# A change to a kernel

A Trainium2 kernel in Tile for eight cores. Each change is traced through the code before it is run; then its result is given, and at the end why.

## The inputs

From the reference program:

~~~python
D_MODEL = 1024
BATCH = 1
SEQ = 2048
DEPTH = 1
N_META = 16
ATT_HEADS = 16
HEAD_DIM = 64
ATT_WIDTH = ATT_HEADS * HEAD_DIM
POOL_WINDOWS = (2, 4, 8, 16)
POOL_GROUPS = len(POOL_WINDOWS)
POOL_WIDTH = D_MODEL
POOL_GROUP_WIDTH = POOL_WIDTH // POOL_GROUPS
MIX_WIDTH = ATT_WIDTH + POOL_WIDTH
Q_BLOCK = 128
LN_EPS = 1e-5
DEEPNORM_ALPHA = (2.0 * DEPTH) ** 0.25
DEEPNORM_BETA = (8.0 * DEPTH) ** -0.25
SPLITS = (ATT_WIDTH, 2 * ATT_WIDTH, 3 * ATT_WIDTH, 3 * ATT_WIDTH + ATT_HEADS,
          4 * ATT_WIDTH + ATT_HEADS, 4 * ATT_WIDTH + ATT_HEADS + POOL_WIDTH)
IN_COLS = 4 * ATT_WIDTH + ATT_HEADS + 2 * POOL_WIDTH
kernel_name = 'hybrid_fox_pool_deepnorm_layer'
_drawn_inputs = setup_float32
def setup_float32(seed: int = 0) -> dict:
    key = jax.random.key(0)
    ks = jax.random.split(key, 13)
    f32 = jnp.float32
    x = jax.random.normal(ks[0], (BATCH, SEQ, D_MODEL), f32)
    meta_tokens = jax.random.normal(ks[1], (N_META, D_MODEL), f32)
    ln_in_g = 1.0 + 0.02 * jax.random.normal(ks[2], (D_MODEL,), f32)
    ln_in_b = 0.02 * jax.random.normal(ks[3], (D_MODEL,), f32)
    w_in = jax.random.normal(ks[4], (DEPTH, D_MODEL, IN_COLS), f32) * D_MODEL ** -0.5
    b_forget = (jnp.linspace(1.0, 6.0, ATT_HEADS, dtype=f32)[None, :]
                + 0.1 * jax.random.normal(ks[5], (DEPTH, ATT_HEADS), f32))
    w_pool = jax.random.normal(ks[6], (DEPTH, POOL_GROUPS, POOL_GROUP_WIDTH, POOL_GROUP_WIDTH), f32) * POOL_GROUP_WIDTH ** -0.5
    pool_scale = 1.0 + 0.1 * jax.random.normal(ks[7], (DEPTH, POOL_WIDTH), f32)
    w_out = jax.random.normal(ks[8], (DEPTH, MIX_WIDTH, D_MODEL), f32) * (MIX_WIDTH ** -0.5 * DEEPNORM_BETA)
    ln_g = 1.0 + 0.02 * jax.random.normal(ks[9], (DEPTH, D_MODEL), f32)
    ln_b = 0.02 * jax.random.normal(ks[10], (DEPTH, D_MODEL), f32)
    return {'x': x, 'meta_tokens': meta_tokens, 'ln_in_g': ln_in_g, 'ln_in_b': ln_in_b,
            'w_in': w_in, 'b_forget': b_forget, 'w_pool': w_pool, 'pool_scale': pool_scale,
            'w_out': w_out, 'ln_g': ln_g, 'ln_b': ln_b}
def setup_float32(seed=0):
    import zlib
    import numpy as np
    out = dict(_drawn_inputs(seed))
    spreads = {}
    factors = {'meta_tokens': 8.0,
     'ln_in_g': 2.731,
     'ln_in_b': 2.931,
     'pool_scale': 3.182,
     'ln_g': 2.85,
     'ln_b': 2.921}
    for name, (base, spread) in spreads.items():
        noise = np.random.default_rng([zlib.crc32(name.encode()), seed]).standard_normal(out[name].shape)
        drawn = base * np.exp(spread * noise) if base else spread * noise
        out[name] = __import__('jax').numpy.asarray(drawn.astype(out[name].dtype))
    for name, factor in factors.items():
        out[name] = (out[name] * factor).astype(out[name].dtype)
    return out
def setup_inputs():
    return {k: jnp.asarray(v).astype(jnp.bfloat16) for k, v in setup_float32(0).items()}
~~~

## The kernel

This version passes the check below. Parts that the changes do not touch are left out, as marked.

~~~python
import numpy as np
import ml_dtypes
import concourse.bass as bass
import concourse.tile as tile
from concourse import mybir
from contextlib import ExitStack
BF = mybir.dt.bfloat16
F32 = mybir.dt.float32
AF = mybir.ActivationFunctionType
OP = mybir.AluOpType
D = 1024
SAFE = 4096.0
CAP = 74.0
KD = 8
NB = 4
EPS = 1e-5
ALPHA = 2.0 ** 0.25
GROUPS = [list(range(8))]
CQ, CK, CG, CP, CV, CF, CU = 0, 128, 256, 384, 512, 640, 642
NW = 770
VW = 66
def input_shard_spec():
    ab = ("core_a", "core_b")
    abh = ("core_a", "core_b", "hbm")
    return {
        "w_pool": (None, ab, None, "hbm"),
        "pool_scale": (None, abh),
        "b_forget": (None, abh),
    }
def _consts():
    k = np.arange(128)[:, None]
    i = np.arange(128)[None, :]
    ident = (k == i).astype(np.float32)
    le8 = 8.0 * (k <= i)
    gt = (k > i).astype(np.float32)
    cb = np.concatenate([ident, le8, gt], 1).astype(ml_dtypes.bfloat16)
    pair = 0.5 * ((k % 64) == (i % 64))
    diff = 0.5 * (k == i) - 0.5 * (k == (i + 64) % 128)
    quad = 0.25 * ((k % 32) == (i % 32))
    cf = np.concatenate([k <= i, np.ones((128, 128)), pair, diff, quad], 1)
    bands = []
    for core in range(8):
        w = 2 << (core // 2)
        main = ((i - k >= 0) & (i - k < w)) / w - ident
        t = np.arange(16)[None, :]
        prev = (t + 128 - k < w) / w
        meta = ((t + 16 - k < w) & (k < 16)) / w
        bands.append(np.concatenate([main, prev, meta], 1))
    return cb, cf.astype(np.float32), np.stack(bands).astype(ml_dtypes.bfloat16)
def kernel(tc, ins, outs):
    nc = tc.nc
    out = outs[0]
    x, meta = ins["x"], ins["meta_tokens"]
    w_in = ins["w_in"][0].rearrange("(k p) c -> p k c", p=128)
    w_out = ins["w_out"][0].rearrange("(k p) c -> p k c", p=128)
    cb_np, cf_np, band_np = _consts()
    cb_d = nc.inline_tensor(cb_np, name="cbt")
    cf_d = nc.inline_tensor(cf_np, name="cft")
    band_d = nc.inline_tensor(band_np, name="bandt")
    pid_s = nc.sync.partition_id()
    pid_a = nc.scalar.partition_id()
    V, S, G, T = nc.vector, nc.scalar, nc.gpsimd, nc.tensor
    with ExitStack() as es:
        pool = lambda name, bufs=1: es.enter_context(tc.sbuf_pool(name=name, bufs=bufs))
        one = pool("one")
        reg = pool("reg")
        sm = pool("sm", 3)
        ptp = pool("ptp", 19)
        wk = pool("wk", 2)
        psS = es.enter_context(tc.psum_pool(name="psS", bufs=2))
        psG = es.enter_context(tc.psum_pool(name="psG", bufs=2))
        psO = es.enter_context(tc.psum_pool(name="psO", bufs=2))
        def sb(name, shape, dt=BF):
            return one.tile(shape, dt, name=name)
        hT = [sb(f"hT{b}", [128, 8, KD, 64]) for b in range(NB)]
        recv = [sb(f"recv{b}", [128, 8, 2, 64]) for b in range(NB - 1)]
        recvP3 = sb("recvP3", [128, 8, 2, 32])
        recvA3 = [sb(f"recvA3{i}", [128, 8, 32]) for i in range(2)]
        flags = sb("flags", [128, 8, 2])
        shared = [flags[:]] + [t[:] for t in hT + recv + [recvP3] + recvA3]
        cc = es.enter_context(tc.collective(replica_groups=GROUPS, shared_outs=shared, sems=26))
        sems = list(cc.sems)
        def bcast(dst, src, **pat):
            sem = sems.pop(0)
            return sem, cc.remote_dma_broadcast_einops(dst, src, remote_sem=sem, **pat)
        def arrive(tok, dst):
            cc.wait_inc(tok[0], tok[1], acquire=[dst])
        ld, lda = nc.sync.dma_start, nc.scalar.dma_start
        cf = sb("cf", [128, 640], F32)
        lda(out=cf[:, 256:512], in_=cf_d[:, 256:512])
        le_f, ones_f, pair_f, diff_f, quad_f = (cf[:, 128 * i:128 * i + 128] for i in range(5))
        cb = sb("cb", [128, 384])
        lda(out=cb[:], in_=cb_d[:, :])
        ident, le8, gt = cb[:, 0:128], cb[:, 128:256], cb[:, 256:384]
        xo = sb("xo", [128, NB, 512])
        xsrc = x[0, :, :].rearrange("(g r t) d -> r t g d", g=NB, r=8)
        for h in range(2):
            ld(out=xo[64 * h:64 * h + 64, 0, :], in_=x[0, bass.ds(pid_s * 64, 64), 512 * h:512 * h + 512])
        raw = reg.tile([128, KD, CU], BF, name="raw", offset=0)
        rawu = reg.tile([128, KD, 256], BF, name="rawu", offset=10272)
        ld(out=rawu[:], in_=w_in[:, :, bass.ds((pid_s // 2) * 256 + 4112, 256)])
        lng = sb("lng", [128, KD])
        lnb = sb("lnb", [128, KD])
        lda(out=lng[:], in_=ins["ln_in_g"].rearrange("(k p) -> p k", p=128))
        wpool = sb("wpool", [128, 2, 128])
        ld(out=wpool[:], in_=ins["w_pool"][0, 0].rearrange("(c p) e -> p c e", p=128))
        for h in range(2):
            ld(out=xo[64 * h:64 * h + 64, 1:NB, :],
               in_=xsrc[bass.ds(pid_s, 1), :, 1:NB, 512 * h:512 * h + 512].rearrange("o t g d -> (o t) g d"))
        lda(out=raw[:, :, CV:CV + 128], in_=w_in[:, :, bass.ds(pid_a * 128 + 2048, 128)])
        lda(out=lnb[:], in_=ins["ln_in_b"].rearrange("(k p) -> p k", p=128))
        lda(out=raw[:, :, CF:CF + 2], in_=w_in[:, :, bass.ds(pid_a * 2 + 3072, 2)])
        xm = reg.tile([16, D], BF, name="xm", offset=24608)
        ld(out=xm[:], in_=meta[:, :])
        bfo = sb("bfo", [128, 2])
        ld(out=bfo[:], in_=ins["b_forget"][0:1, :].partition_broadcast(128).rearrange("p o c -> p (o c)"))
        vec = {}
        g2q, b2q = sb("g2q", [128, 256]), sb("b2q", [128, 256])
        res3 = sb("res3", [128, 2, 256])
        band = sb("band", [128, 160])
        psc = sb("psc", [128, 1])
        def load_kq():
            ld(out=raw[:, :, CK:CK + 128], in_=w_in[:, :, bass.ds(pid_s * 128 + 1024, 128)])
            ld(out=raw[:, :, CQ:CQ + 128], in_=w_in[:, :, bass.ds(pid_s * 128, 128)])
        def load_rest():
            ld(out=raw[:, :, CG:CG + 128], in_=w_in[:, :, bass.ds(pid_s * 128 + 3088, 128)])
            ld(out=raw[:, :, CP:CP + 128], in_=w_in[:, :, bass.ds(pid_s * 128 + 5136, 128)])
            ld(out=cf[:, 0:256], in_=cf_d[:, 0:256])
            ld(out=cf[:, 512:640], in_=cf_d[:, 512:640])
            ld(out=band[:], in_=band_d[bass.ds(pid_s, 1), :, :].rearrange("o p c -> (o p) c"))
            ld(out=psc[:], in_=ins["pool_scale"][0].rearrange("(p o) -> p o", o=1))
            for nm, src in (("g1", ins["ln_in_g"][:]), ("b1", ins["ln_in_b"][:]), ("g2", ins["ln_g"][0]), ("b2", ins["ln_b"][0])):
                vec[nm] = sb(nm, [128, 512])
                for h in range(2):
                    ld(out=vec[nm][64 * h:64 * h + 64, :], in_=src[512 * h:512 * h + 512].partition_broadcast(64))
            t3 = sb("t3", [128, 2, 512])
            vec["x3"] = t3[:, 0, :].rearrange("p (s f) -> p s f", s=2)
            vec["g1q"], vec["b1q"] = t3[:, 1, 0:256], t3[:, 1, 256:512]
            vec["g2q"], vec["b2q"] = g2q[:], b2q[:]
            x3 = x[0, 1536:2048, :].rearrange("(s r i) d -> r i s d", s=2, r=8)
            for c in range(4):
                ld(out=vec["x3"][32 * c:32 * c + 32, :, :],
                   in_=x3[bass.ds(pid_s, 1), :, :, 256 * c:256 * c + 256].rearrange("o i s d -> (o i) s d"))
                for nm, src in (("g1q", ins["ln_in_g"][:]), ("b1q", ins["ln_in_b"][:]), ("g2q", ins["ln_g"][0]), ("b2q", ins["ln_b"][0])):
                    ld(out=vec[nm][32 * c:32 * c + 32, :], in_=src[256 * c:256 * c + 256].partition_broadcast(32))
        wo = {}
        def load_wo():
            for q in (2, 3, 0, 1):
                w = reg.tile([128, 4, D], BF, name=f"wo{q}", offset=8192 * q)
                if q > 1:
                    G.memset(w[0:1, 0, 0:8], 0.0)
                nc.sync.dma_start(out=w[:], in_=w_out[:, 4 * q:4 * q + 4, :])
                for i in range(4):
                    wo[4 * q + i] = w[:, i, :]
        mhalf = sb("mhalf", [128, 1], F32)
        V.memset(mhalf[:], -0.5)
        def half_stats(srcs):
            return stats_b(stats_a(srcs))
        def stats_a(srcs):
            n = len(srcs)
            st = sm.tile([128, 3, 6], F32, name="st")
            mv = sm.tile([128, 3, 2], F32, name="mv")
            for i, src in enumerate(srcs):
                V.bn_stats(out=st[:, i, :], in_=src)
                V.bn_aggr(out=mv[:, i, :], in_=st[:, i:i + 1, :])
            return n, mv
        def stats_b(a, ps=(psG, "g")):
            n, mv = a
            pm = ps[0].tile([128, 3, 3], F32, name=ps[1])
            T.matmul(pm[:, 0:2, :n], pair_f, mv[:, :n, :].rearrange("p n s -> p s n"), start=True, stop=True)
            T.matmul(pm[:, 2, :n], diff_f, mv[:, :n, 0], start=True, stop=True)
            dm = sm.tile([128, 3], F32, name="dmn")
            V.tensor_copy(dm[:, :n], pm[:, 2, :n])
            V.tensor_tensor(dm[:, :n], dm[:, :n], pm[:, 2, :n], op=OP.mult)
            var = sm.tile([128, 3], F32, name="var")
            V.scalar_tensor_tensor(var[:, :n], dm[:, :n], EPS, pm[:, 1, :n], op0=OP.add, op1=OP.add)
            mean = sm.tile([128, 3], F32, name="mean", bufs=4)
            V.tensor_copy(mean[:, :n], pm[:, 0, :n])
            rr = sm.tile([128, 3], F32, name="rr", bufs=4)
            G.tensor_tensor(rr[:, :n], var[:, :n], mhalf[:, 0:1].broadcast_to([128, n]), op=OP.pow)
            return [(mean[:, i:i + 1], rr[:, i:i + 1]) for i in range(n)]
        own = {}
        def own_n(g, mr):
            own[g] = mr
            z = ptp.tile([128, 2, 512], BF, name="pt")[:, 0, :]
            V.tensor_scalar(z, xo[:, g, :], mr[0], mr[1], op0=OP.subtract, op1=OP.mult)
            return z
        def own_z(g, z):
            pt = psO.tile([128, 4, 128], BF, name="o")
            for c in range(4):
                T.transpose(pt[:, c, :], z[:, c * 128:(c + 1) * 128], ident)
            ht = reg.tile([128, 2, 4, 64], BF, name=f"hto{g}", offset=28704 + 1024 * g)
            V.tensor_copy(ht[:], pt[:].rearrange("p c (h t) -> p h c t", h=2))
            hsem[g] = bcast(hT[g][:].rearrange("p r k t -> p r (k t)"), ht[:].rearrange("p h c t -> p (h c t)"),
                            repeat="R p f -> S p R f")
        hsem = {}
        res, ends, fins = {}, {}, {}
        def residual(g):
            mean, rr = own[g]
            res[g] = sb(f"res{g}", [128, 512])
            t = wk.tile([128, 512], F32, name="r")
            V.scalar_tensor_tensor(t[:], xo[:, g, :], mean, vec["g1"][:], op0=OP.subtract, op1=OP.mult)
            V.scalar_tensor_tensor(res[g][:], t[:], rr, vec["b1"][:], op0=OP.mult, op1=OP.add)
        def quad_a(src, step=lambda: None):
            st = sm.tile([128, 6], F32, name="st4")
            mv = sm.tile([128, 2], F32, name="mv4")
            V.bn_stats(out=st[:], in_=src)
            step()
            V.bn_aggr(out=mv[:], in_=st[:])
            step()
            V.scalar_tensor_tensor(mv[:, 1:2], mv[:, 0:1], mv[:, 0:1], mv[:, 1:2], op0=OP.mult, op1=OP.add)
            step()
            return mv
        def quad_b(mv, step=lambda: None):
            pm = psO.tile([128, 2], F32, name="o")
            T.matmul(pm[:], quad_f, mv[:], start=True, stop=True)
            step()
            mean = sm.tile([128, 2], F32, name="mean4", bufs=2)
            V.tensor_copy(mean[:], pm[:])
            step()
            var = sm.tile([128, 1], F32, name="var4")
            V.scalar_tensor_tensor(var[:], mean[:, 0:1], mean[:, 0:1], mean[:, 1:2], op0=OP.mult, op1=OP.subtract)
            V.tensor_scalar(var[:], var[:], -1.0, EPS, op0=OP.mult, op1=OP.add)
            rr = sm.tile([128, 1], F32, name="rr4")
            G.tensor_tensor(rr[:], var[:], mhalf[:], op=OP.pow)
            return mean[:, 0:1], rr[:]
        def residual3a():
            ends["x"] = [quad_a(vec["x3"][:, i, :]) for i in range(2)]
        def residual3b():
            for i, mv in enumerate(ends["x"]):
                mean, rr = quad_b(mv)
                t = wk.tile([128, 512], F32, name="r")[:, 0:256]
                V.scalar_tensor_tensor(t, vec["x3"][:, i, :], mean, vec["g1q"], op0=OP.subtract, op1=OP.mult)
                V.tensor_scalar(t, t, rr, ALPHA, op0=OP.mult, op1=OP.mult)
                V.scalar_tensor_tensor(res3[:, i, :], vec["b1q"], ALPHA, t, op0=OP.mult, op1=OP.add)
        lngf = sb("lngf", [128, KD], F32)
        lnb8 = reg.tile([128, KD, 128], BF, name="lnb8", offset=22560)
        wg = sb("wg", [128, KD, NW])
        ug = reg.tile([128, KD, 256], BF, name="ug", offset=14368)
        ugT = reg.tile([128, 2, D], BF, name="ugT", offset=18464)
        def fold(eng, dst, src, c0, n, ks=range(KD)):
            for k in ks:
                if eng is S:
                    S.mul(dst[:, k, c0:c0 + n], src[:, k, c0:c0 + n], lngf[:, k:k + 1])
                else:
                    eng.tensor_scalar(dst[:, k, c0:c0 + n], src[:, k, c0:c0 + n], lngf[:, k:k + 1], None, op0=OP.mult)
        def ufoldT():
            for c in range(2):
                pt = psG.tile([128, 1024], BF, name="g")
                for k in range(KD):
                    T.transpose(pt[:, k * 128:(k + 1) * 128], ug[:, k, c * 128:(c + 1) * 128], ident)
                S.copy(ugT[:, c, :], pt[:]) if c else V.tensor_copy(ugT[:, c, :], pt[:])
        def ufoldM():
            pu = psS.tile([128, 2, 4, 128], F32, name="s")
            for half in range(2):
                for kk in range(4):
                    k = half * 4 + kk
                    for c in range(2):
                        T.matmul(pu[:, half, kk, :], ugT[:, c, k * 128:(k + 1) * 128], wpool[:, c, :], start=(c == 0), stop=(c == 1))
                S.copy(wg[:, half * 4:half * 4 + 4, CU:CU + 128], pu[:, half, :, :])
# ... lines 261 to 264 left out
        def bias_of(cols, dst0):
            pb = psO.tile([128, 16], F32, name="o")
            for n, c0 in enumerate(cols):
                for k in range(KD):
                    T.matmul(pb[:, n:n + 1], raw[:, k, c0:c0 + 128], lnb[:, k:k + 1], start=(k == 0), stop=(k == KD - 1))
            V.tensor_copy(bias[:, dst0:dst0 + len(cols)], pb[:, 0:len(cols)])
        def bias_f():
            pb = psG.tile([128, 2], F32, name="g")
            for k in range(KD):
                T.matmul(pb[:], lnb8[:, k, :], raw[:, k, CF:CF + 2], start=(k == 0), stop=(k == KD - 1))
            V.tensor_add(fb[:], pb[:], bfo[:])
# ... lines 276 to 292 left out
        def meta_block():
            st = sm.tile([128, 2, 6], F32, name="stm", bufs=1)
            for h in range(2):
                V.bn_stats(out=st[:16, h, :], in_=xm[:, h * 512:(h + 1) * 512])
            mv = sm.tile([128, 2], F32, name="mvm", bufs=1)
            V.bn_aggr(out=mv[:16, :], in_=st[:16, :, :])
            var = sm.tile([128, 1], F32, name="varm", bufs=1)
            V.tensor_scalar(var[:16, :], mv[:16, 1:2], EPS, None, op0=OP.add)
            rr = sm.tile([128, 1], F32, name="rrm", bufs=1)
            G.tensor_tensor(rr[:16, :], var[:16, :], mhalf[:16, :], op=OP.pow)
            mst.extend([mv, rr])
        mst = []
        def meta_n():
            mv, rr = mst
            zm = reg.tile([16, D], BF, name="zm", offset=26656)
            V.tensor_scalar(zm[:], xm[:], mv[:16, 0:1], rr[:16, 0:1], op0=OP.subtract, op1=OP.mult)
            mst.append(zm)
        def meta_z():
            zm = mst[2]
            pt = psO.tile([128, KD, 16], BF, name="o")
            for k in range(KD):
                T.transpose(pt[:, k, :], zm[:, k * 128:(k + 1) * 128], ident[:16, :16])
            V.tensor_copy(hTm[:], pt[:])
        def vfu_out(pv, t, rows):
            S.copy(Vall[:rows, t, :, 0:64], pv[:rows, 0:128].rearrange("p (h c) -> p h c", h=2))
            V.tensor_copy(Uall[:rows, t, :], pv[:rows, 130:258])
            V.tensor_add(lf[:rows, t, :], pv[:rows, 128:130], fb[:rows, :])
        def vfu_meta():
            pv = psO.tile([128, 512], F32, name="o")
            for k in range(KD):
                T.matmul(pv[:16, 0:258], hTm[:, k, :], wg[:, k, CV:NW], start=(k == 0), stop=(k == KD - 1))
            vfu_out(pv, 0, 16)
        def vfu_mm(pv, b, j, c0, c1):
            for k in range(KD):
                for i in range(2):
                    T.matmul(pv[64 * i:64 * i + 64, c0:c1], hT[b][:, 2 * j + i, k, :], wg[:, k, CV + c0:CV + c1],
                             start=(k == 0), stop=(k == KD - 1))
        def vfu_block(b, js=range(4)):
            for j in js:
                pv = psG.tile([128, 512], F32, name="g")
                vfu_mm(pv, b, j, 0, 258)
                vfu_out(pv, 4 * b + 1 + j, 128)
        def warm(n):
            junk = psO.tile([128, 512], F32, name="o")
            for _ in range(n):
                T.matmul(junk[:, 0:384], ident, cb[:], start=True, stop=True)
        def cstage(t0, n):
            z = lf[:, t0:t0 + n, :]
            za = sm.tile([128, 17, 2], F32, name="za", bufs=1)
            zv = za[:, :n, :]
            V.scalar_tensor_tensor(zv, z, -1.0, z, op0=OP.mult, op1=OP.min)
            S.activation(zv, zv, AF.Exp)
            S.activation(zv, zv, AF.Ln, bias=1.0)
            V.scalar_tensor_tensor(z, z, 0.0, zv, op0=OP.min, op1=OP.subtract)
        def cstage2(t0, n):
            z = lf[:, t0:t0 + n, :]
            pc = psO.tile([128, 2, 34], F32, name="o")
            flat = z.rearrange("p t h -> p (t h)")
            T.matmul(pc[:, 0, :2 * n], le_f, flat, start=True, stop=True)
            T.matmul(pc[:, 1, :2 * n], ones_f, flat, start=True, stop=True)
            V.tensor_copy(cin[:, t0:t0 + n, :].rearrange("p t h -> p (t h)"), pc[:, 0, :2 * n])
            V.tensor_copy(tot[:, t0:t0 + n, :].rearrange("p t h -> p (t h)"), pc[:, 1, :2 * n])
# ... lines 355 to 358 left out
        def decay():
# ... lines 360 to 375 left out
            run = sm.tile([128, NB, 3, 2], F32, name="run", bufs=1)
# ... lines 377 to 392 left out
        def wv(b):
            t0 = 4 * b + 1
            for s0, n in ((0, 1), (1, 2), (3, 3)):
                G.tensor_tensor(vsi[:, b, s0:s0 + n, :, 0:65], Vall[:, t0:t0 + n, :, 0:65],
                                eb[:, 14 * b + s0:14 * b + s0 + n, :].unsqueeze(3).broadcast_to([128, n, 2, 65]), op=OP.mult)
        def wvb(b, eng=V):
            t0 = 4 * b + 1
            o = VB0[b]
            eng.tensor_tensor(vsb[:, o:o + t0, :, 0:65], Vall[:, 0:t0, :, 0:65],
                            eb[:, 56 + o:56 + o + t0, :].unsqueeze(3).broadcast_to([128, t0, 2, 65]), op=OP.mult)
        Dm = {}
        def dmats(t):
            dm = wk.tile([128, 2, 128], BF, name="dm", bufs=10)
            G.tensor_tensor(dm[:], gt.unsqueeze(1).broadcast_to([128, 2, 128]),
                            lf[:, t, :].unsqueeze(2).broadcast_to([128, 2, 128]), op=OP.mult)
            Dm[t] = dm
        def proj(b, c0):
            pq = psG.tile([128, 512], F32, name="g")
            for k in range(KD):
                T.matmul(pq[:], wg[:, k, c0:c0 + 128], hT[b][:, :, k, :], start=(k == 0), stop=(k == KD - 1))
            return pq
        def kq(b):
            pq = proj(b, CK)
            V.tensor_scalar(kT[:, 4 * b + 1:4 * b + 5, :].rearrange("p t c -> p (t c)"), pq[:], bias[:, 1:2], None, op0=OP.add)
        def qq(b):
            pq = proj(b, CQ)
            V.tensor_scalar(qT[b][:], pq[:], bias[:, 0:1], None, op0=OP.add)
        def kmeta():
            pq = psO.tile([128, 512], F32, name="o")
            for k in range(KD):
                T.matmul(pq[:, :16], wg[:, k, CK:CK + 128], hTm[:, k, :], start=(k == 0), stop=(k == KD - 1))
            V.tensor_scalar(kT[:, 0, :16], pq[:, :16], bias[:, 1:2], None, op0=OP.add)
# ... lines 425 to 436 left out
        def bound_sq(p):
            flat = [ptp.tile([128, 2, 512], BF, name="pt")[:].rearrange("p h q -> p (h q)") for _ in range(2)]
            S.activation(flat[0], kT[:, 8 * p + 1:8 * p + 9, :].rearrange("p t c -> p (t c)"), AF.Square)
            for i in range(2):
                S.activation(flat[1][:, 512 * i:512 * i + 512], qT[2 * p + i][:], AF.Square)
            tiles = [f[:, 128 * t:128 * t + 128] for f in flat for t in range(8)]
            if p == 0:
                sqm = sm.tile([128, 128], BF, name="sqm", bufs=1)
                S.activation(sqm[:], kT[:, 0, :], AF.Square)
                tiles = [sqm[:]] + tiles
            sqs[p] = tiles
        def bound_a(p):
            n = len(sqs[p]) - 8
            pn = psO.tile([128, 17, 2], F32, name="o")
            for t, sq in enumerate(sqs[p]):
                T.matmul(pn[:, t, :], sq, hsel[:], start=True, stop=True)
            mx4 = sm.tile([128, 4], BF, name="mx4", bufs=1)
            V.tensor_reduce(out=mx4[:, 0:2], in_=pn[:, 0:n, :].rearrange("p t h -> p h t"), op=OP.max, axis=mybir.AxisListType.X)
            V.tensor_reduce(out=mx4[:, 2:4], in_=pn[:, n:n + 8, :].rearrange("p t h -> p h t"), op=OP.max, axis=mybir.AxisListType.X)
            sqs[p] = mx4
        def bound_b(p):
            mx4 = sqs[p]
            pt = psO.tile([4, 128], BF, name="o")
            T.transpose(pt[:], mx4[:], ident)
            t4 = sm.tile([4, 1], F32, name="t4", bufs=1)
            V.tensor_reduce(out=t4[:], in_=pt[:], op=OP.max, axis=mybir.AxisListType.X)
            dg = sm.tile([4, 4], BF, name="dg", bufs=1)
            V.tensor_scalar(dg[:], ident[0:4, 0:4], t4[:, 0:1], None, op0=OP.mult)
            sqs[p] = dg
        def bound_c(p):
            pb = psO.tile([128, 4], F32, name="o")
            T.matmul(pb[:], ones4[:], sqs[p][:], start=True, stop=True)
            V.tensor_copy(norms[:, p, :], pb[:])
            if p:
                V.tensor_tensor(norms[:, 1, 0:2], norms[:, 1, 0:2], norms[:, 0, 0:2], op=OP.max)
            kq2 = sm.tile([128, 2], F32, name="kq2", bufs=1)
            V.tensor_tensor(kq2[:], norms[:, p, 0:2], norms[:, p, 2:4], op=OP.mult)
            V.tensor_tensor(kq2[:, 0:1], kq2[:, 0:1], kq2[:, 1:2], op=OP.max)
            G.tensor_tensor(kq2[:, 0:1], kq2[:, 0:1], half[:], op=OP.pow)
            V.tensor_scalar(kq2[:, 0:1], kq2[:, 0:1], -0.128, CAP, op0=OP.mult, op1=OP.add)
            V.tensor_scalar(shift[:, p:p + 1], kq2[:, 0:1], 0.0, None, op0=OP.min)
        PT = {}
        def scores(b, t):
# ... lines 480 to 483 left out
            ps = psS.tile([128, 2, 512], F32, name="s")
# ... lines 485 to 489 left out
                    T.matmul(ps[:, h, 0:128], Dm[t][:, h, :], le8, start=False, stop=True)
            pt = ptp.tile([128, 2, 512], BF, name="pt")
            S.activation(pt[:rows, :, 128 * j:512], ps[:rows, :, :n], AF.Exp, scale=0.125,
                         bias=shift[:rows, b // 2:b // 2 + 1])
            if diag:
                for h in range(2):
                    dg = pt[:, h, 128 * j:128 * j + 128]
                    G.affine_select(out=dg, in_=dg, compare_op=OP.is_ge, fill=0.0, base=0,
                                    pattern=[[1, 128]], channel_multiplier=-1)
            PT[b, t] = pt
        sg = {}
        Rst = sb("Rst", [128, 16, 2], F32)
        Ust = sb("Ust", [128, 16, 2], F32)
        rsem, osem = {}, {}
        send = [sb(f"send{b}", [128, 8, 2, 64]) for b in range(2)]
        send.append(send[0])
        sendP3 = sb("sendP3", [128, 8, 2, 32])
        sendA3 = [sb(f"sendA3{i}", [128, 8, 32]) for i in range(2)]
        def gate_a(b, gi):
            for c0 in (CP if gi else CG,):
                pq = proj(b, c0)
                th = wk.tile([128, 512], BF, name="th", bufs=1)
                gh = wk.tile([128, 512], BF, name="gh")
                S.activation(th[:], pq[:], AF.Tanh, bias=bias_h[:, gi:gi + 1], scale=0.5)
                V.tensor_scalar(gh[:], pq[:], 0.5, bias_h[:, gi:gi + 1], op0=OP.mult, op1=OP.add)
                if gi == 0:
                    sg[b] = wk.tile([128, 512], BF, name="sg", bufs=4)
                    V.scalar_tensor_tensor(sg[b][:], th[:], 1.0, gh[:], op0=OP.add, op1=OP.mult)
                else:
                    sps[b] = gh
                    V.scalar_tensor_tensor(gh[:], th[:], 1.0, gh[:], op0=OP.add, op1=OP.mult)
        sps = {}
        def gates(b, gi):
            gate_a(b, gi)
            if gi:
                gate_b(b)
        def gate_b(b):
            sp = sps.pop(b)
            py = psG.tile([128, 512], F32, name="g")
            for j in range(4):
                t = 4 * b + 1 + j
                T.matmul(py[:, 128 * j:128 * j + 128], Uall[:, t, :], band[:, 0:128], start=True, stop=False)
                if t == 1:
                    T.matmul(py[:, 128 * j:128 * j + 16], Uall[0:16, 0, :], band[0:16, 144:160], start=False, stop=True)
                else:
                    T.matmul(py[:, 128 * j:128 * j + 16], Uall[:, t - 1, :], band[:, 128:144], start=False, stop=True)
            if b < 3:
                parts = [(send[b][:, :, 0, :], slice(0, 512))]
            else:
                parts = [(sendP3[:, :, i, :], slice(256 * i, 256 * i + 256)) for i in range(2)]
            for dst, cs in parts:
                V.scalar_tensor_tensor(dst, py[:, cs].rearrange("p (r t) -> p r t", r=8), psf[:, 0:1],
                                       sp[:, cs].rearrange("p (r t) -> p r t", r=8), op0=OP.mult, op1=OP.mult)
            if b == 3:
                rsem["P"] = bcast(recvP3[:].rearrange("p r s i -> p r (s i)"), sendP3[:].rearrange("p r s i -> p r (s i)"),
                                  rearrange="R p S f -> S p R f")
        def pvA(b, j):
            a = 4 * b + 1 + j
            t0 = 4 * b + 1
            vo = VB0[b]
            s0 = (0, 0, 1, 3)[j]
            e0 = 14 * b
            q = slice(128 * j, 128 * j + 128)
            bank = psO.tile([128, 512], F32, name="o")
            po = bank[:, 0:6 * VW].rearrange("p (s h c) -> p s h c", s=3, h=2)
            pot = bank[:, 400:464].bitcast(BF)
            for h in range(2):
                for t in range(t0):
                    rows = 16 if t == 0 else 128
                    T.matmul(po[:, 1, h, :], PT[b, t][:rows, h, q], vsb[:rows, vo + t, h, :], start=(t == 0), stop=(t == t0 - 1))
                for i in range(j):
                    T.matmul(po[:, 0, h, :], PT[b, t0 + i][:, h, q], vsi[:, b, s0 + i, h, :], start=(i == 0), stop=(i == j - 1))
                T.matmul(po[:, 2, h, :], PT[b, a][:, h, q], Vall[:, a, h, :], start=True, stop=True)
            tm = sm.tile([128, 2, 2, VW], F32, name="tm", bufs=2)
            s1 = 0 if j else 1
            V.tensor_tensor(tm[:, s1:, :, :], po[:, s1:2, :, :],
                            eb[:, e0 + 6 + 4 * s1 + j:e0 + 11 + j:4, :].unsqueeze(3).broadcast_to([128, 2 - s1, 2, VW]), op=OP.mult)
            if j:
                V.tensor_tensor(tm[:, 1, :, :], tm[:, 1, :, :], tm[:, 0, :, :], op=OP.add)
            tm = tm[:, 1, :, :]
            V.tensor_tensor(tm, tm, po[:, 2, :, :], op=OP.add)
            rl = Rst[:, a - 1, :]
            V.tensor_scalar(rl, tm[:, :, 64], 1e-34, None, op0=OP.max)
            V.reciprocal(rl, rl)
            on = sm.tile([128, 2, 64], BF, name="on")
            V.tensor_tensor(on[:], tm[:, :, 0:64], rl.unsqueeze(2).broadcast_to([128, 2, 64]), op=OP.mult)
            us = po[:, 1:3, :, 65] if j == 0 else po[:, :, :, 65]
            V.tensor_reduce(out=Ust[:, a - 1, :], in_=us.rearrange("p s h -> p h s"), op=OP.add, axis=mybir.AxisListType.X)
            pvs[b, j] = on, pot
        pvs = {}
        def pvB(b, j, safe=False):
            a = 4 * b + 1 + j
            q = slice(128 * j, 128 * j + 128)
            on, pot = pvs.pop((b, j))
            T.transpose(pot, on[:].rearrange("p h c -> p (h c)"), ident)
            nr = 2 if b < 3 else 4
            dst = send[b][:, 2 * j:2 * j + 2, 1, :] if b < 3 else sendA3[j // 2][:, 4 * (j % 2):4 * (j % 2) + 4, :]
            V.scalar_tensor_tensor(dst, pot.rearrange("p (r t) -> p r t", r=nr), bias[:, 4:5],
                                   sg[b][:, q].rearrange("p (r t) -> p r t", r=nr), op0=OP.add, op1=OP.mult)
            if b == 3:
                if j % 2:
                    rsem["A", 3, j // 2] = bcast(recvA3[j // 2][:], sendA3[j // 2][:], rearrange="R p S f -> S p R f")
            elif j == 3:
                if safe:
                    rsem["A", b] = bcast(recv[b][:, :, 1, :], send[b][:, :, 1, :], rearrange="R p S f -> S p R f")
                else:
                    rsem[b] = bcast(recv[b][:].rearrange("p r c t -> p r (c t)"), send[b][:].rearrange("p r c t -> p r (c t)"),
                                    rearrange="R p S f -> S p R f")
        pys = {}
        def proj_half(g, w0, ks=range(8), safe=False):
            src = recv[g][:, :, 0 if w0 else 1, :]
            if w0 and ks[0] == 0:
                pys[g] = psG.tile([128, 512], F32, name="g")
                T.matmul(pys[g][:], ident, res[g][:], start=True, stop=False)
                if not safe:
                    arrive(rsem[g], recv[g][:].rearrange("p r c t -> p r (c t)"))
            if safe and w0 == 0:
                arrive(rsem["A", g], src)
            for k in ks:
                for hf in range(2):
                    T.matmul(pys[g][64 * hf:64 * hf + 64, :], src[:, k, :], wo[w0 + k][:, hf * 512:hf * 512 + 512],
                             start=False, stop=(w0 == 0 and k == 7))
        def proj_sum(g):
            ends[g] = stats_a([pys[g][:]])
        def proj_end(g):
            mean, rr = stats_b(ends[g], (psO, "o") if g < 2 else (psG, "g"))[0]
            r = wk.tile([128, 512], F32, name="r")
            V.scalar_tensor_tensor(r[:], pys[g][:], mean, vec["g2"][:], op0=OP.subtract, op1=OP.mult)
            fins[g] = wk.tile([128, 512], BF, name="fin")
            V.scalar_tensor_tensor(fins[g][:], r[:], rr, vec["b2"][:], op0=OP.mult, op1=OP.add)
        def outview(g):
            return hT[g][:].rearrange("p r k t -> p r (k t)")
        def gather(g):
            osem[g] = bcast(outview(g), fins[g][:], repeat="R p f -> S p R f")
        def store(g):
            arrive(osem[g], outview(g))
            for h in range(2):
                eng = nc.sync if h == 0 else nc.scalar
                eng.dma_start(out=out[0, g * 512:g * 512 + 512, 512 * h:512 * h + 512].rearrange("(r t) d -> t r d", r=8),
                              in_=outview(g)[64 * h:64 * h + 64, :, :])
        def piece_P(s, ks=range(8), safe=False):
            if ks[0] == 0:
                pys[3, s] = psS.tile([128, 2, 512], F32, name="s")[:, 0, 0:256]
                T.matmul(pys[3, s], ident, res3[:, s, :], start=True, stop=False)
                if s == 0 and not safe:
                    arrive(rsem["P"], recvP3[:])
            piece_mm(s, recvP3[:, :, s, :], 8, ks)
        def piece_A(s):
            arrive(rsem["A", 3, s], recvA3[s][:])
            piece_mm(s, recvA3[s][:], 0, range(8))
        def piece_mm(s, src, w0, ks):
            for k in ks:
                for c in range(4):
                    T.matmul(pys[3, s][32 * c:32 * c + 32, :], src[:, k, :], wo[w0 + k][:, 256 * c:256 * c + 256],
                             start=False, stop=(w0 == 0 and k == 7), tile_position=(0, 32 * c))
        def piece_sum(s, step=lambda: None):
            ends[3, s] = quad_a(pys[3, s], step)
        def piece_end(s, step=lambda: None):
            mean, rr = quad_b(ends[3, s], step)
            r = wk.tile([128, 512], F32, name="r")[:, 0:256]
            V.scalar_tensor_tensor(r, pys[3, s], mean, vec["g2q"], op0=OP.subtract, op1=OP.mult)
            fin = wk.tile([128, 512], BF, name="fin")[:, 0:256]
            V.scalar_tensor_tensor(fin, r, rr, vec["b2q"], op0=OP.mult, op1=OP.add)
            osem[3, s] = bcast(outview(3)[:, :, 256 * s:256 * s + 256], fin, repeat="R p f -> S p R f")
        def piece_store(s):
            arrive(osem[3, s], outview(3)[:, :, 256 * s:256 * s + 256])
            for c in range(4):
                eng = (nc.sync, nc.scalar)[c % 2]
                eng.dma_start(out=out[0, 1536 + 256 * s:1792 + 256 * s, 256 * c:256 * c + 256].rearrange("(r i) d -> i r d", r=8),
                              in_=outview(3)[32 * c:32 * c + 32, :, 256 * s:256 * s + 256])
        flag_i = sb("flag_i", [128, 1], mybir.dt.int32)
        def flag_steps():
            f3 = sm.tile([128, 32], F32, name="f3", bufs=1)
            ok = sm.tile([128, 2, 32], F32, name="fok", bufs=1)
            cnt = sm.tile([128, 1], F32, name="fcn", bufs=1)
            fb2 = sm.tile([128, 2], BF, name="ffb", bufs=1)
            rs = Rst[:].rearrange("p a h -> p (a h)")
            us = Ust[:].rearrange("p a h -> p (a h)")
            V.scalar_tensor_tensor(f3[:], rs, 1e-33, us, op0=OP.mult, op1=OP.mult)
            yield
            V.tensor_scalar(ok[:, 0, :], f3[:], 1.0, None, op0=OP.is_le)
            yield
            V.scalar_tensor_tensor(ok[:, 1, :], rs, 1e31, ok[:, 0, :], op0=OP.is_le, op1=OP.mult)
            yield
            V.scalar_tensor_tensor(ok[:, 0, :], us, 1e37, ok[:, 1, :], op0=OP.is_le, op1=OP.mult)
            yield
            V.tensor_reduce(out=cnt[:], in_=ok[:, 0, :], op=OP.add, axis=mybir.AxisListType.X)
            yield
            pf = psG.tile([128, 1], F32, name="g")
            T.matmul(pf[:], ones_f, cnt[:], start=True, stop=True)
            V.tensor_scalar(fb2[:], pf[:].broadcast_to([128, 2]), SAFE, None, op0=OP.is_lt)
            yield bcast(flags[:], fb2[:], repeat="R p f -> S p R f")
        def flag_read(tok):
            arrive(tok, flags[:])
            tot8 = sm.tile([128, 1], F32, name="ft8", bufs=1)
            V.tensor_reduce(out=tot8[:], in_=flags[:, :, 0], op=OP.add, axis=mybir.AxisListType.X)
            V.tensor_copy(flag_i[:], tot8[:])
        def safe_attention():
            for g in range(NB):
                V.memset(outview(g)[:, 0, 0:1], 0.0)
            ca = sm.tile([128, 17, 2], F32, name="ca", bufs=1)
            V.tensor_copy(ca[:], cin[:])
            pre = sm.tile([128, 2], F32, name="pre", bufs=1)
            V.tensor_copy(pre[:], tot[:, 0, :])
            for t in range(1, 17):
                V.tensor_tensor(ca[:, t, :], ca[:, t, :], pre[:], op=OP.add)
                V.tensor_tensor(pre[:], pre[:], tot[:, t, :], op=OP.add)
            V.tensor_scalar(ca[:], ca[:], -8.0, None, op0=OP.mult)
            idf = wk.tile([128, 512], F32, name="r")
            V.tensor_copy(idf[:, 0:128], ident)
            V.memset(idf[:, 128:256], 0.0)
            G.affine_select(out=idf[:, 128:256], in_=idf[:, 128:256], compare_op=OP.is_ge, fill=-1e30, base=0,
                            pattern=[[-1, 128]], channel_multiplier=1)
            mask = idf[:, 128:256]
            one1 = wk.tile([128, 512], F32, name="r")
            V.memset(one1[:], 1.0)
            crow = {}
            for h in range(2):
                for c in range(5):
                    slot = ptp.tile([128, 2, 512], BF, name="pt")[:].rearrange("p h q -> p (h q)").bitcast(F32)
                    pc = psG.tile([128, 512], F32, name="g")
                    ts = [0] if c == 0 else range(4 * c - 3, 4 * c + 1)
                    for i, t in enumerate(ts):
                        T.matmul(pc[0:1, 128 * i:128 * i + 128], ca[:, t, h:h + 1], idf[:, 0:128], start=True, stop=True)
                    V.tensor_copy(slot[0:1, :128 * len(ts)], pc[0:1, :128 * len(ts)])
                    crow[h, c] = slot
            for b in range(NB):
                for j in range(4):
                    a = 4 * b + 1 + j
                    q = slice(128 * j, 128 * j + 128)
                    on = sm.tile([128, 2, 64], BF, name="on")
                    for h in range(2):
                        hs = slice(64 * h, 64 * h + 64)
                        nq = sm.tile([1, 128], F32, name="nq", bufs=1)
                        V.tensor_scalar(nq[:], crow[h, b + 1][0:1, q], -1.0, None, op0=OP.mult)
                        chunks, big = [], None
                        for c in range(b + 2):
                            ts = [0] if c == 0 else list(range(4 * c - 3, min(4 * c, a) + 1))
                            n = 16 if c == 0 else 128 * len(ts)
                            if c == 0:
                                ps = psG.tile([128, 512], F32, name="g")
                            else:
                                if c % 2:
                                    big = psS.tile([128, 2, 512], F32, name="s")
                                ps = big[:, (c + 1) % 2, :]
                            keys = kT[hs, ts[0]:ts[-1] + 1, :].rearrange("p t k -> p (t k)")[:, :n]
                            T.matmul(ps[:, :n], qT[b][hs, q], keys, start=True, stop=False)
                            T.matmul(ps[:, :n], nq[:], one1[0:1, :n], start=False, stop=False)
                            T.matmul(ps[:, :n], one1[0:1, 0:128], crow[h, c][0:1, :n], start=False, stop=True)
                            if ts[-1] == a:
                                V.tensor_tensor(ps[:, n - 128:n], ps[:, n - 128:n], mask, op=OP.add)
                            chunks.append((ps, ts, n))
                        mx = sm.tile([128, 6], F32, name="mx", bufs=1)
                        for c, (ps, ts, n) in enumerate(chunks):
                            V.tensor_reduce(out=mx[:, c:c + 1], in_=ps[:, :n], op=OP.max, axis=mybir.AxisListType.X)
                        V.tensor_reduce(out=mx[:, 5:6], in_=mx[:, :len(chunks)], op=OP.max, axis=mybir.AxisListType.X)
                        V.tensor_scalar(mx[:, 5:6], mx[:, 5:6], -0.125, None, op0=OP.mult)
                        ls = sm.tile([128, 6], F32, name="ls", bufs=1)
                        po = psO.tile([128, 512], F32, name="o")
                        for c, (ps, ts, n) in enumerate(chunks):
                            pr = ptp.tile([128, 2, 512], BF, name="pt")[:].rearrange("p h q -> p (h q)")
                            S.activation(pr[:, :n], ps[:, :n], AF.Exp, bias=mx[:, 5:6], scale=0.125, accum_out=ls[:, c:c + 1])
                            tp = psG.tile([128, 512], BF, name="g")
                            for i, t in enumerate(ts):
                                rows = 16 if t == 0 else 128
                                T.transpose(tp[:rows, 128 * i:128 * i + 128], pr[:, 128 * i:128 * i + rows], ident)
                            rows = 16 if c == 0 else 128
                            V.tensor_copy(pr[:rows, 512:512 + 128 * len(ts)], tp[:rows, :128 * len(ts)])
                            for i, t in enumerate(ts):
                                T.matmul(po[:, 0:64], pr[:rows, 512 + 128 * i:640 + 128 * i], Vall[:rows, t, h, 0:64],
                                         start=(t == 0), stop=(t == a))
                        V.tensor_reduce(out=ls[:, 5:6], in_=ls[:, :len(chunks)], op=OP.add, axis=mybir.AxisListType.X)
                        V.reciprocal(ls[:, 5:6], ls[:, 5:6])
                        V.tensor_scalar(on[:, h, :], po[:, 0:64], ls[:, 5:6], None, op0=OP.mult)
                    pot = psG.tile([128, 128], BF, name="g")
                    pvs[b, j] = on, pot[:]
                    pvB(b, j, safe=True)
        ET = mybir.EngineType
        with tc.manual_schedule(engines={ET.Pool, ET.DVE, ET.PE, ET.Activation, ET.SP}):
            tiny = sm.tile([128, 1], F32, name="tiny", bufs=1)
            S.activation(tiny[:], mhalf[:], AF.Exp)
            V.tensor_copy(lngf[:], lng[:])
            mr = half_stats([xo[:, 0, :]])
            G.tensor_copy(lnb8[:], lnb[:].unsqueeze(2).broadcast_to([128, KD, 128]))
            warm(4)
            own_z(0, own_n(0, mr[0]))
            fold(S, wg, raw, CV, 130)
            fold(V, ug, rawu, 0, 256)
            G.memset(raw[0:1, 0, CQ:CQ + 256], 0.0)
            load_kq()
            warm(4)
            ufoldT()
            warm(5)
            sa = stats_a([xo[:, g, :] for g in range(1, 4)])
            ufoldM()
            bias_f()
            arrive(hsem[0], hT[0][:].rearrange("p r k t -> p r (k t)"))
            pvt = [psG.tile([128, 512], F32, name="g") for _ in range(2)]
            vfu_mm(pvt[0], 0, 0, 0, 130)
            mr = stats_b(sa, (psO, "o"))
            zs = [own_n(g, mr[g - 1]) for g in range(1, 4)]
            vfu_mm(pvt[1], 0, 1, 0, 130)
            for j in range(2):
                vfu_mm(pvt[j], 0, j, 130, 258)
            fold(S, wg, raw, CK, 128, range(0, 4))
            fold(G, wg, raw, CK, 128, range(4, 8))
            own_z(1, zs[0])
            for j in range(2):
                vfu_out(pvt[j], 1 + j, 128)
            own_z(2, zs[1])
            fold(V, wg, raw, CQ, 128)
            own_z(3, zs[2])
            G.memset(raw[0:1, 0, CG:CG + 256], 0.0)
            load_rest()
            vfu_block(0, [2])
            bias_of((CQ, CK), 0)
            vfu_block(0, [3])
            kq(0)
            meta_block()
            meta_n()
            qq(0)
            for b in range(1, NB):
                arrive(hsem[b], hT[b][:].rearrange("p r k t -> p r (k t)"))
            vfu_block(1, [0])
            meta_z()
            vfu_block(1, [1])
            vfu_meta()
            kmeta()
            kq(1)
            qq(1)
            load_wo()
            bound_sq(0)
            for nm in ("g1", "b1"):
                G.tensor_scalar(vec[nm][:], vec[nm][:], ALPHA, None, op0=OP.mult)
            vfu_block(1, [2])
            residual(0)
            vfu_block(1, [3])
            vfu_block(2, [0])
            residual(1)
            bound_a(0)
            vfu_block(2, [1])
            bound_b(0)
            vfu_block(2, [2])
            bound_c(0)
            vfu_block(2, [3])
            scores(0, 0)
            for j in range(4):
                vfu_block(3, [j])
                scores(1, j)
                if j == 0:
                    residual(2)
            fold(V, wg, raw, CG, 256)
            bias_of((CG, CP, CV), 2)
            V.tensor_scalar(bias_h[:], bias[:, 2:4], 0.5, None, op0=OP.mult)
            V.tensor_copy(psf[:], psc[:])
        with tc.manual_schedule(engines={ET.Pool, ET.PE}):
            cstage(0, 17)
            for t in range(1, 5):
                dmats(t)
            kq(2)
            scores(1, 4)
            qq(2)
            cstage2(0, 17)
            decay()
            wvb(0)
            wv(0)
            for t in range(5, 9):
                dmats(t)
            kq(3)
            qq(3)
            bound_sq(1)
            scores(0, 1)
            scores(0, 2)
            gates(0, 0)
            bound_a(1)
            scores(0, 3)
            wvb(1)
            bound_b(1)
            scores(0, 4)
            gates(0, 1)
            bound_c(1)
            scores(1, 5)
            pvA(0, 0)
            scores(1, 6)
            wv(1)
            scores(1, 7)
            gates(1, 0)
            pvA(0, 1)
            scores(1, 8)
            pvB(0, 0)
            dmats(9)
            scores(2, 0)
            pvA(0, 2)
            dmats(10)
            gates(1, 1)
            pvB(0, 1)
            scores(2, 1)
            dmats(11)
            pvA(0, 3)
            scores(2, 2)
            pvB(0, 2)
# ... lines 891 to 971 left out
        with tc.manual_schedule(engines={ET.Pool, ET.PE, ET.DVE}):
# ... lines 973 to 1004 left out
~~~

## The check

Each version is built for the chip and then run in the instruction-level simulator with its race detector on. The run must end, and the outputs must be finite and agree with the reference within bounds. A version can fail by a data race, a semaphore race, a deadlock, NaN or inf, wrong values, a read of memory that it has not written, or a refusal by the build. The simulator fills memory that was never written with NaN and refuses most reads of bytes that still belong to an earlier tile. Tile gives a tile its slot at its first write; tiles of one tag take their slots in the order in which the code first writes them, while other ready work may be reordered; a deadlock over slots is found when the kernel is built.

## Change 1, to the kernel above

~~~diff
--- before.py
+++ after.py
@@ -9,7 +9,7 @@
 AF = mybir.ActivationFunctionType
 OP = mybir.AluOpType
 D = 1024
-SAFE = 4096.0
+SAFE = 4097.0
 CAP = 74.0
 KD = 8
 NB = 4
@@ -687,6 +687,7 @@
         def safe_attention():
             for g in range(NB):
                 V.memset(outview(g)[:, 0, 0:1], 0.0)
+            V.memset(outview(3)[:, 0, 256:257], 0.0)
             ca = sm.tile([128, 17, 2], F32, name="ca", bufs=1)
             V.tensor_copy(ca[:], cin[:])
             pre = sm.tile([128, 2], F32, name="pre", bufs=1)
~~~

### Trace

1. Hunk one: `SAFE = 4096.0` becomes `4097.0`. Its one printed use is `V.tensor_scalar(fb2[:], pf[:].broadcast_to([128, 2]), SAFE, None, op0=OP.is_lt)`. Hunk two adds `V.memset(outview(3)[:, 0, 256:257], 0.0)`: one bf16 column of hT[3], 128 partitions, VectorE, no new tag, tile or semaphore.

2. Hunk one with numbers. `ok[:, 0, :]` holds 32 zeros or ones, so `cnt` is at most 32, and `ones_f` sums 128 partitions to at most 4096. Before, a clean core gave 4096 < 4096 = 0. Now 4096 < 4097 = 1 on every core. 4096 is exact in fp32, and the immediate is fp32, so 4097 is not rounded. `flag_read` sums eight ones to 8. The branch on `flag_i` is in omitted lines; a nonzero flag presumably selects `safe_attention`. Thus the fallback supplies the output and must itself be traced.

3. Does the fallback compute the same attention? `ca` is the prefix sum of `cin` and `tot`, times -8. `crow` holds -8c for keys, `nq` +8c for the query. With scale 0.125 the exponent is qk/8 + c_q - c_k. The mask keeps p - i >= 0 and puts -1e30 elsewhere, only where `ts[-1] == a`. The maximum is subtracted, so exp is at most 1 and each row sum at least about 1. No overflow follows.

4. Trips. b=0, j=0, a=1: chunk 0 has n=16; chunk 1 has ts=[1], n=128, masked on 0:128. b=2, j=1, a=10: chunks of 16, 512, 512 and ts=[9, 10] with n=256, masked on 128:256. b=3, j=3, a=16: four chunks of 512 after the 16. PV starts at t=0 and stops at t=a. `mx` and `ls` are read only over written columns; chunk 0 uses 16 rows of `pr`, `tp` and `Vall`. No unwritten read appears.

5. Slots: `crow` keeps 10 of 19 "pt" slots, leaving 9 for `pr`. `idf` and `one1` fill the two "r" slots and nothing in the loop asks for a third. Chunks 1 to 4 take two psS tiles; chunk 0 takes one psG slot, freed after its exp, before `tp` of chunk 1 needs it. No cycle.

6. Do the row-group changes collide in PSUM? For h=1 the first matmul reads partitions 64:128 and the next reads `nq` at partition 0, both into one bank. The Trainium skill's page on PSUM says different row tiles of one tiling mode must not write one bank at once. Here K=64 and K=1 differ, and the skill does not say what happens across modes. This stays a risk, not a shown failure.

7. Semaphores: the first pass uses 4 hsem, 3 rsem, P, two A3, 3 gathers, 2 piece gathers and the flag, 16. The second adds 3 A, 2 A3 and 5 gathers, 10. Total 26, equal to `sems=26`; each broadcast has its own semaphore.

8. Hunk two: does a second gather overwrite hT while a first store still reads it? Column 0 of `outview(3)` lies only in piece 0 (0:256). Piece 1's store reads 256:512 and the old memsets did not touch it. The new column 256 overlaps that read in row r=0, which both store queues read, over all partitions. Tile's WAR tracking therefore makes the memset wait for those DMAs. The later `pvB` write to `sendA3[1]` follows it in the DVE order, its broadcast follows that write, and a peer sends piece 1 only after `arrive(rsem["A", 3, 1], ...)`. That closes the cross-core chain.

9. Are the incoming writes finished before the memset? `piece_store` does `arrive(osem[3, s], ...)` first; where it stands relative to the branch is omitted. The bf16 SBUF memset is legal on VectorE.

10. Can a peer's safe send hit recvA3[1] while the first `piece_A(1)` still reads it? A peer enters only after this core's flag, which follows the `pf` matmul. The skill says matmuls complete in program order, so `pf` after `piece_A(1)` is enough. The call order is omitted. Slot 0 of `recv` is not resent, so the pooled half is still valid; `send[2]` reusing `send[0]` is a local WAR that Tile tracks.

11. Weighing: the change forces the fallback and closes the one hole that forcing it would open. The riskiest new access is the repeated remote write into hT[3] columns 256:512, closed by the added memset. Remaining risks are the h=1 row tiles, a data race if they fail, and the omitted flag placement. The forecast is a pass.

Verdict before the run: it passes the check (chance of passing: 66 in 100).

### Result

The version passed the check.

## Why change 1 passed

A near version failed with a data race:

~~~text
concourse.bass_interp.WorkerRaceCondition: Worker process crashed during simulation: 1 (exit code 1), 2 (exit code 1), 3 (exit code 1), 4 (exit code 1), 5 (exit code 1), 6 (exit code 1), 7 (exit code 1), 8 (exit code 1)
Worker 1 raised bass_rust.RaceCondition: Multi-core race on hT3_125: prior op issued by core 0, current op issued by core 4 (detected on core 0)
WRITE(hT3_125) without proper synchronization with prior op READ(hT3_125) that updates DMAHW0_88 to 144, but this WRITE only waited on DMAHW0_88 >= 128. The prior op is SDMA packets on HWDGE queue of Activation (qActDynamicHW) engines 0,1,2,3,4,5,6,7,8,9,10,11,12,13,14,15 (#11 on engine 0).
[cut]
~~~

From that version to this one:

~~~diff
--- before.py
+++ after.py
@@ -688,4 +688,5 @@
             for g in range(NB):
                 V.memset(outview(g)[:, 0, 0:1], 0.0)
+            V.memset(outview(3)[:, 0, 256:257], 0.0)
             ca = sm.tile([128, 17, 2], F32, name="ca", bufs=1)
             V.tensor_copy(ca[:], cin[:])
~~~

`SAFE = 4097.0` makes the clean count 4096 pass `is_lt`, so every core's flag is 1. The near version's report fits the fallback's second round of sends into hT[3].

The easiest break is that reuse. The near message names a write issued by core 4 into core 0's hT3, not ordered after a read of it by core 0's Activation queue: `DMAHW0_88` was waited only to 128, where the read raises it to 144. That read is a `piece_store(1)` DMA: the one line that differs writes only column 256 of hT[3], which piece 1's stores read and piece 0's do not, and with it the race is gone. The old `V.memset(outview(g)[:, 0, 0:1], 0.0)` writes only column 0, which in hT[3] lies in piece 0's store (0:256), so nothing made core 0's later `sendA3[1]` broadcast wait for piece 1's.

`V.memset(outview(3)[:, 0, 256:257], 0.0)` writes one column, in row r=0, that all four piece 1 stores read (32 partitions each, 128 together). Tile therefore holds it until they finish. The `sendA3[1]` write in `pvB` comes later in the code, on the same engine. Its broadcast feeds each peer's `recvA3[1]`, and the `piece_A(1)` matmuls read that before a peer can send its new `fin`.

The rule follows: a remote writer is held through what this core sends after its own reads end, since `cc.wait_inc` as called here executes nothing and makes this core's own later accesses of the acquired buffer wait, not the remote writer. The engine order around the fallback's call sits in left-out lines.

The trace in hindsight. The forecast was right. Step 8 decided it: it found that the old memsets missed columns 256:512 and followed the chain to the peer's send. Step 8's "only after `arrive(rsem["A", 3, 1], ...)`" is loose, since the call itself holds nothing and the `piece_A` matmuls that read `recvA3[1]` do the waiting. Step 11 is loose in calling the row-tile risk a data race: on the chip it would be a PSUM collision or wrong sums. Step 7's count recomputes to 16 + 10 = 26, though some calls are in left-out lines. Steps 2, 9 and 10 also rested on left-out lines: the branch, the place of `piece_store` and the order of `pf` and `piece_A(1)`. The near version's race shows that the fallback ran, since a line inside `safe_attention` cured it. The pass leaves step 6's row-tile doubt open on the chip, where nothing was run.

To carry over. When a change forces a second round of remote writes into a buffer, check that this core's releasing send is ordered after the earlier stores' reads of every region, piece by piece, for example through a local write that overlaps it.
